# A change to a kernel

A Trainium2 kernel in Tile for eight cores. Each change is traced through the code before it is run; then its result is given, and at the end why.

## The inputs

From the reference program:

~~~python
D_MODEL = 1024
BATCH = 1
SEQ = 1024
DEPTH = 2
GRID_W = 64
CTX_LEN = 256
EPS = 1e-6
F_GROUPS = 4
F_GDIM = 64
F_WIDTH = F_GROUPS * F_GDIM
NA_HEADS = 8
HEAD_DIM = 64
NA_WIDTH = NA_HEADS * HEAD_DIM
NA_WIN_R = 8
NA_WIN_C = 16
ATTN_SCALE = HEAD_DIM ** -0.5
ROPE_BASE = 10000.0
ROPE_HALF = HEAD_DIM // 2
ROPE_PER_AXIS = HEAD_DIM // 4
CONV_WIDTH = 256
CONV_K = 3
N_BRANCH = 3
COL_F = 0
COL_Q = COL_F + F_WIDTH
COL_K = COL_Q + NA_WIDTH
COL_V = COL_K + NA_WIDTH
COL_CX = COL_V + NA_WIDTH
COL_CB = COL_CX + CONV_WIDTH
COL_CC = COL_CB + CONV_WIDTH
COL_G = COL_CC + CONV_WIDTH
IN_WIDTH = COL_G + N_BRANCH * D_MODEL
N_EXPERTS = 16
N_GROUPS = 4
EXPERTS_PER_GROUP = N_EXPERTS // N_GROUPS
TOPK_GROUPS = 1
TOP_K = 2
D_EXPERT = 512
MOE_BLOCK = 128
kernel_name = 'hybrid_fourier_na_conv_grouped_moe_dit'
_drawn_inputs = setup_float32
def setup_float32(seed: int = 0) -> dict:
    key = jax.random.key(0)
    ks = jax.random.split(key, 24)
    D = D_MODEL
    def nrm(k, shape, scale):
        return jax.random.normal(k, shape, jnp.float32) * scale
    return {
        'x': nrm(ks[0], (BATCH, SEQ, D), 1.0),
        'c': nrm(ks[1], (BATCH, D), 1.0),
        'ctx': nrm(ks[2], (BATCH, CTX_LEN, D), 1.0),
        'c_ctx': nrm(ks[3], (D,), 1.0),
        'ada_w': nrm(ks[4], (DEPTH, D, 6 * D), 0.5 * D ** -0.5),
        'ada_b': nrm(ks[5], (DEPTH, 6 * D), 0.02),
        'norm1_g': 1.0 + nrm(ks[6], (DEPTH, D), 0.05),
        'w_in': nrm(ks[7], (DEPTH, D, IN_WIDTH), D ** -0.5),
        'qn_g': 1.0 + nrm(ks[8], (DEPTH, HEAD_DIM), 0.05),
        'kn_g': 1.0 + nrm(ks[9], (DEPTH, HEAD_DIM), 0.05),
        'rpb': nrm(ks[10], (DEPTH, NA_HEADS, 2 * NA_WIN_R - 1, 2 * NA_WIN_C - 1), 0.2),
        'conv_w': nrm(ks[11], (DEPTH, CONV_K, CONV_WIDTH), CONV_K ** -0.5),
        'w_f': nrm(ks[12], (DEPTH, F_WIDTH, D), F_WIDTH ** -0.5),
        'w_na': nrm(ks[13], (DEPTH, NA_WIDTH, D), NA_WIDTH ** -0.5),
        'w_cv': nrm(ks[14], (DEPTH, CONV_WIDTH, D), CONV_WIDTH ** -0.5),
        'w_o': nrm(ks[15], (DEPTH, D, D), D ** -0.5),
        'norm2_g': 1.0 + nrm(ks[16], (DEPTH, D), 0.05),
        'router_w': nrm(ks[17], (D, N_EXPERTS), D ** -0.5),
        'router_b': nrm(ks[18], (N_EXPERTS,), 0.01),
        'w1': nrm(ks[19], (DEPTH, N_EXPERTS, D, D_EXPERT), D ** -0.5),
        'w3': nrm(ks[20], (DEPTH, N_EXPERTS, D, D_EXPERT), D ** -0.5),
        'w2': nrm(ks[21], (DEPTH, N_EXPERTS, D_EXPERT, D), D_EXPERT ** -0.5),
    }
def setup_float32(seed=0):
    import zlib
    import numpy as np
    out = dict(_drawn_inputs(seed))
    spreads = {}
    factors = {'qn_g': 5.909, 'kn_g': 5.512, 'rpb': 6.499}
    for name, (base, spread) in spreads.items():
        noise = np.random.default_rng([zlib.crc32(name.encode()), seed]).standard_normal(out[name].shape)
        drawn = base * np.exp(spread * noise) if base else spread * noise
        out[name] = __import__('jax').numpy.asarray(drawn.astype(out[name].dtype))
    for name, factor in factors.items():
        out[name] = (out[name] * factor).astype(out[name].dtype)
    return out
def setup_inputs():
    return {k: jnp.asarray(v).astype(jnp.bfloat16) for k, v in setup_float32(0).items()}
~~~

## The kernel

This version passes the check below. Parts that the changes do not touch are left out, as marked.

~~~python
import math
import numpy as np
import ml_dtypes
import concourse.bass as bass
import concourse.tile as tile
from concourse import mybir
BF = mybir.dt.bfloat16
F16 = mybir.dt.float16
F32 = mybir.dt.float32
U32 = mybir.dt.uint32
ACT = mybir.ActivationFunctionType
ALU = mybir.AluOpType
AX = mybir.AxisListType
RG = [list(range(8))]
W8 = ("core_a", "core_b", "hbm")
NEG = -1.0e30
EPS = 1e-6
D = 1024
KC = 8
def input_shard_spec():
    return {
        "x": (None, W8, None),
        "ctx": (None, W8, None),
        "ada_w": (None, None, W8),
        "ada_b": (None, W8),
        "rpb": (None, W8, None, None),
        "conv_w": (None, None, W8),
        "w1": (None, W8, None, None),
        "w3": (None, W8, None, None),
        "w2": (None, W8, None, None),
    }
def _perm():
    P = np.zeros((128, 128), np.float32)
    for b in (0, 64):
        for d in range(32):
            P[b + d, b + d + 32] = -1.0
            P[b + d + 32, b + d] = 1.0
    return P
def _consts():
# ... lines 40 to 54 left out
    C, S = np.cos(ang) / 8.0, np.sin(ang) / 8.0
# ... lines 56 to 61 left out
    pos = np.arange(1024)
    row = (pos // 64).astype(np.float64)
    col = (pos % 64).astype(np.float64)
    inv = 10000.0 ** (-np.arange(16) / 16.0)
    a = np.concatenate([row[:, None] * inv, col[:, None] * inv], -1)
    cosT = np.cos(a).T
    sinT = np.sin(a).T
    c["rope_c"] = np.tile(cosT, (4, 1)).astype(np.float32)
    c["rope_s"] = np.tile(sinT, (4, 1)).astype(np.float32)
# ... lines 71 to 85 left out
    c["rev16"] = np.tile((16.0 - np.arange(16))[None, :], (128, 1)).astype(np.float32)
# ... lines 87 to 104 left out
def kernel(tc, ins, outs):
    nc = tc.nc
    cst = {k: nc.inline_tensor(np.ascontiguousarray(v), name="cst_" + k) for k, v in _consts().items()}
    H2 = [nc.dram_tensor("h2all%d" % l, [1280, D], BF) for l in range(2)]
    YS = [nc.dram_tensor("ysend", [1280, D], BF)] * 2
    YR = [nc.dram_tensor("yrecv", [1280, D], BF)] * 2
    pid = nc.sync.partition_id()
    with tc.sbuf_pool(name="cp", bufs=1) as cp, \
            tc.sbuf_pool(name="wp", bufs=1) as wp, \
            tc.sbuf_pool(name="kp", bufs=1) as kp, \
            tc.tile_pool(name="psm", bufs=4, space=bass.MemoryType.PSUM) as psm, \
            tc.tile_pool(name="pss", bufs=2, space=bass.MemoryType.PSUM) as pss:
        def pm(shape=(128, 512), dt=F32):
            return psm.tile(list(shape), dt, tag="m", name="pm")
        def pst():
            return pss.tile([128, 1024], F32, tag="s", name="pst")
        rr = [0]
        def evac(out, in_):
            rr[0] += 1
            if rr[0] % 2:
                nc.vector.tensor_copy(out, in_)
            else:
                nc.scalar.activation(out, in_, ACT.Copy)
        DEP = mybir.DependencyInfo(mybir.DependencyClass.Sync, mybir.DependencyReason.DATA)
        ORD = mybir.DependencyInfo(mybir.DependencyClass.NoSync, mybir.DependencyReason.DATA)
        def gated(ins_, gate):
            if gate is not None:
                tc.add_manual_dep(ins_.ins, gate.ins.name, DEP, reason="gate")
            return ins_
        def table(name):
            return tc.keep_in_program_order(nc.scalar.preload_act_table_set(name))
        def behind(ins_, pre):
            tc.add_manual_dep(ins_.ins, pre.ins.name, ORD, reason="table")
            return ins_
        vec = kp.tile([68, 128], BF, name="vec")
# ... lines 140 to 143 left out
        mats = cp.tile([128, 4 * 128 + 64 + 128], BF, name="mats")
# ... lines 145 to 151 left out
        def load_ada(l):
            r = []
            for hh in range(2):
                t = wp.tile([128, KC, 384], BF, tag="wg", bufs=3, name="adaw")
                nc.sync.dma_start(out=t[:], in_=ins["ada_w"][l, :, 384 * hh:384 * hh + 384].rearrange("(a p) f -> p a f", p=128))
                r.append(t)
            return r
        adaw = load_ada(0)
        xr = kp.tile([128, D], BF, tag="xg", bufs=2, name="xr")
        nc.scalar.dma_start(out=xr[:], in_=ins["x"][0, :, :])
        cr = kp.tile([32, D], BF, tag="xg", bufs=2, name="cr")
# ... lines 163 to 168 left out
        rp = kp.tile([30, 31], BF, name="rp")
        nc.scalar.dma_start(out=rp[:], in_=ins["rpb"][:, 0, :, :].rearrange("l r c -> (l r) c"))
        def load_win(l):
            w = ins["w_in"]
            wqk = wp.tile([128, KC, 128], BF, tag="wqk", name="wqk")
            wrow = wp.tile([128, KC, 128], BF, tag="wrow", name="wrow")
            wcv = wp.tile([128, KC, 96], BF, tag="wcv", name="wcv")
            wff = wp.tile([128, KC, 64], BF, tag="wff", name="wff")
            def ld(dst, off, n):
                nc.sync.dma_start(out=dst, in_=w[l, :, bass.ds(off, n)].rearrange("(a p) f -> p a f", p=128))
# ... lines 179 to 185 left out
        def load_wg(l, g):
            r = []
            for pc in range(6):
                t = wp.tile([128, KC, 512], BF, tag="wg", bufs=3, name="wg")
                gated(nc.sync.dma_start(out=t[:], in_=ins["w_in"][l, :, 2560 + 512 * pc:3072 + 512 * pc].rearrange("(a p) f -> p a f", p=128)), g)
                r.append(t)
            return r
        W = load_win(0)
        t64 = cp.tile([64, 64], BF, name="t64")
        nc.sync.dma_start(out=t64[:], in_=cst["t64"][bass.ds(pid, 1), :, :].rearrange("a g m -> g (a m)"))
        rope_c = cp.tile([128, 1024], F32, name="rope_c")
        rope_s = cp.tile([128, 1024], F32, name="rope_s")
        perm = cp.tile([128, 128], F32, name="perm")
# ... lines 199 to 201 left out
        dfc = cp.tile([128, 2, 2, 256], BF, name="dfc")
        dft = cp.tile([128, 2, 8, 513], BF, name="dft")
        vals = cp.tile([128, 2, 10, 6], BF, name="vals")
        rev16 = cp.tile([128, 16], F32, name="rev16")
        rwt = cp.tile([128, KC, 16], BF, name="rwt")
        rbt = cp.tile([128, 16], BF, name="rbt")
        def late_consts(g):
            def ld(o, i):
                gated(nc.sync.dma_start(out=o, in_=i), g)
            ld(dft[:, 0], cst["dft_c"][:].rearrange("(a p) f -> p a f", p=128))
            ld(dft[:, 1], cst["dft_s"][:].rearrange("(a p) f -> p a f", p=128))
            for q in range(2):
                ld(dfc[:, q], cst["dfc"][q, :, :].rearrange("(a p) f -> p a f", p=128))
        def router_consts(g):
            def ld(o, i):
                gated(nc.sync.dma_start(out=o, in_=i), g)
            ld(vals[:].rearrange("p a b c -> p (a b c)"), cst["vals"][:])
            ld(rev16[:], cst["rev16"][:])
            ld(rwt[:], ins["router_w"][:, :].rearrange("(a p) f -> p a f", p=128))
            ld(rbt[:], ins["router_b"][:].unsqueeze(0).to_broadcast([128, 16]))
        iota = cp.tile([128, 512], F16, name="iota")
        nc.gpsimd.iota(iota[:], [[1, 512]], base=1, channel_multiplier=0, allow_small_or_imprecise_dtypes=True)
        pidx = cp.tile([128, 1], F32, name="pidx")
        nc.gpsimd.iota(pidx[:], [[1, 1]], base=0, channel_multiplier=1, allow_small_or_imprecise_dtypes=True)
        g4 = cp.tile([128, 2, 4], F32, name="g4")
        nc.gpsimd.iota(g4[:], [[0, 2], [1, 4]], base=0, channel_multiplier=0, allow_small_or_imprecise_dtypes=True)
        eps = cp.tile([128, 1], F32, name="eps")
        nc.vector.memset(eps[:], EPS)
        rst = cp.tile([128, 54], F32, name="rst")
# ... lines 231 to 235 left out
        vT = cp.tile([128, 68], F32, name="vT")
        nc.vector.tensor_copy(vT[:], tv[:])
        sc = cp.tile([128, KC, 2], BF, name="sc")
# ... lines 239 to 241 left out
        rpT = cp.tile([31, 30], BF, name="rpT")
        nc.vector.tensor_copy(rpT[:], tr[:])
        modall = cp.tile([128, 2, 48, 2], F32, name="modall")
        def mods(l, aw):
# ... lines 246 to 251 left out
            mo = kp.tile([128, 6, 2], F32, tag="mo", name="mo")
# ... lines 253 to 258 left out
        xT = cp.tile([128, KC, 160], F32, name="xT")
# ... lines 260 to 268 left out
        coef = cp.tile([128, 2, 2, 2, KC], F32, name="coef")
        g1h = cp.tile([128, 2, KC, 2], F32, name="g1h")
        def coefs(l):
            for w in range(2):
                for v in range(2):
                    nc.vector.scalar_tensor_tensor(
                        coef[:, l, w, v, :], modall[:, l, 24 * w + 8:24 * w + 16, v], 1.0,
                        vT[:, 16 + 16 * w + 8 * l:24 + 16 * w + 8 * l], ALU.add, ALU.mult)
            nc.vector.tensor_scalar(g1h[:, l], modall[:, l, 16:24, :], 0.5, None, ALU.mult)
        coefs(0)
        def norm_mod(l, w, T, out):
            sq = kp.tile([128, KC, 160], BF, tag="send", name="sq")
# ... lines 281 to 286 left out
            rs = kp.tile([128, 160], F32, tag="rs", name="rs")
            behind(nc.scalar.activation(rs[:, 0:T], ps[:, 0:T], ACT.Ln, bias=eps[:]), pre)
            nc.scalar.activation(rs[:, 0:T], rs[:, 0:T], ACT.Exp, scale=-0.5)
            xn = kp.tile([128, KC, 160], F32, tag="t5", name="xn")
            nc.vector.tensor_tensor(xn[:, :, 0:T], xT[:, :, 0:T], rs[:, 0:T].unsqueeze(1).to_broadcast([128, KC, T]), ALU.mult)
            for k in range(KC):
                for v, (a, b) in enumerate(((0, 128), (128, 160))):
                    if b > T:
                        continue
                    A = coef[:, l, w, v, k:k + 1]
                    B = modall[:, l, 24 * w + k, v:v + 1]
# ... lines 298 to 301 left out
        for l in range(2):
            last = l == 1
            wqk, wrow, wcv, wff = W
            Bt = kp.tile([128, 16, 64], BF, tag="Bt", name="Bt")
            nc.gpsimd.memset(Bt[:], NEG)
            pb = pst()
            for kc in range(64):
# ... lines 309 to 316 left out
            Bi = kp.tile([128, 9, 64], BF, tag="Bi", name="Bi")
# ... lines 318 to 325 left out
            wfT = kp.tile([64, KC, 128], BF, tag="wfT", name="wfT")
# ... lines 327 to 331 left out
            gain = kp.tile([128, 1], F32, tag="gain", name="gain")
            nc.vector.tensor_copy(gain[64:128, :], vT[64:128, 66 + l:67 + l])
            nc.vector.tensor_scalar(gain[0:64, :], vT[0:64, 66 + l:67 + l], 0.125, None, ALU.mult)
            ho = kp.tile([128, KC, 160], BF, tag="ho", name="ho")
            norm_mod(l, 0, 160, ho)
            hall = kp.tile([128, 8, KC, 160], BF, tag="hall", name="hall")
# ... lines 338 to 342 left out
            hctx = kp.tile([128, KC, 8, 32], BF, tag="hT1", name="hctx")
# ... lines 344 to 348 left out
            wbr = wp.tile([128, 8, D], BF, tag="wbr", name="wbr")
# ... lines 350 to 356 left out
            wo = wp.tile([128, KC, D], BF, tag="wo", name="wo")
            gated(nc.sync.dma_start(out=wo[:], in_=ins["w_o"][l, :, :].rearrange("(a p) f -> p a f", p=128)), g_hall)
            if l == 0:
                router_consts(g_hall)
                zt = kp.tile([128, D], BF, tag="yo", bufs=2, name="zt")
                nc.gpsimd.memset(zt[:], 0.0)
                gated(nc.sync.dma_start(out=YS[l][:, :].rearrange("(a p) f -> p a f", p=128),
                                        in_=zt[:].unsqueeze(1).to_broadcast([128, 10, D])), g_hall)
            wA = wp.tile([128, 2, KC, 512], BF, tag="wA", name="wA")
            gated(nc.sync.dma_start(out=wA[:, 0], in_=ins["w1"][l, 0, :, :].rearrange("(a p) f -> p a f", p=128)), g_hall)
            gated(nc.sync.dma_start(out=wA[:, 1], in_=ins["w3"][l, 0, :, :].rearrange("(a p) f -> p a f", p=128)), g_hall)
            def hblk(blk, k):
                if blk < 2:
                    return hall[:, 4 * blk:4 * blk + 4, k, 0:128]
                return hctx[:, k].rearrange("p r t -> p (r t)")
            T = 128 if last else 160
            tg = kp.tile([128, KC, 3, 160], BF, tag="tg", name="tg")
            def gate_unit(u_):
                pc, h2_ = u_ // 2, u_ % 2
                b, hf = pc // 2, pc % 2
                ps = pm((128, 2, 160))
                for q in range(2):
                    cidx = 2 * h2_ + q
                    for k in range(KC):
                        nc.tensor.matmul(ps[:, q, 0:T], lhsT=wg[pc][:, k, cidx * 128:cidx * 128 + 128], rhs=ho[:, k, 0:T],
                                         start=(k == 0), stop=(k == KC - 1))
                m0 = 4 * hf + 2 * h2_
                nc.scalar.activation(tg[:, m0:m0 + 2, b, 0:T], ps[:, :, 0:T], ACT.Tanh, scale=0.5)
            gdone = [0]
            def gates(upto):
                while gdone[0] < min(upto, 12):
                    gate_unit(gdone[0])
                    gdone[0] += 1
# ... lines 390 to 392 left out
            qT = kp.tile([128, 1280], BF, tag="qT", name="qT")
            kT = kp.tile([128, 1280], BF, tag="kT", name="kT")
            kL = kp.tile([64, 1280], BF, tag="kL", name="kL")
            preq = table("natural_log_exp_and_others")
            for blk in (2, 0, 1):
                N = 512 if blk < 2 else 256
# ... lines 399 to 402 left out
                sq = kp.tile([128, 512], BF, tag="qsq", name="qsq")
# ... lines 404 to 406 left out
                rs = kp.tile([128, 512], F32, tag="xg", bufs=2, name="qrs")
                behind(nc.scalar.activation(rs[:, 0:N], p2[:, 0:N], ACT.Ln, bias=eps[:]), preq)
                nc.scalar.activation(rs[:, 0:N], rs[:, 0:N], ACT.Exp, scale=-0.5)
                qn = kp.tile([128, 512], F32, tag="qn", name="qn")
                nc.vector.scalar_tensor_tensor(qn[:, 0:N], ps[:, 0:N], gain[:], rs[:, 0:N], ALU.mult, ALU.mult)
                if blk < 2:
                    p3 = pm()
                    nc.tensor.matmul(p3[:], lhsT=perm[:], rhs=qn[:], start=True, stop=True)
                    t1 = kp.tile([128, 512], F32, tag="yo", bufs=2, name="qt1")
                    nc.vector.tensor_tensor(t1[:], p3[:], rope_s[:, o:o + 512], ALU.mult)
                    t2 = kp.tile([128, 512], F32, tag="yo", bufs=2, name="qt2")
                    nc.gpsimd.tensor_tensor(t2[:], qn[:], rope_c[:, o:o + 512], ALU.mult)
                    nc.vector.tensor_tensor(qn[:], t1[:], t2[:], ALU.add)
                cs = slice(o, o + N)
# ... lines 421 to 425 left out
            vab = kp.tile([128, 10, 128], BF, tag="vab", name="vab")
# ... lines 427 to 433 left out
            cdg = kp.tile([32, 3, 32], BF, tag="cdg", name="cdg")
            for q in range(3):
                nc.vector.tensor_scalar(cdg[:, q, :], ident[0:32, 0:32], vT[0:32, 60 + 3 * l + q:61 + 3 * l + q], None, ALU.mult)
            ux = kp.tile([32, 1026], BF, tag="hT0", name="ux")
            uc = kp.tile([32, 258], BF, tag="uc", name="uc")
            for u_ in (ux, uc):
                n = u_.shape[1]
                nc.gpsimd.memset(u_[:, 0:1], 0.0)
                nc.gpsimd.memset(u_[:, n - 1:n], 0.0)
            cb = kp.tile([32, 1280], BF, tag="cb", name="cb")
            send = kp.tile([128, 8, 160], BF, tag="send", name="send")
            for blk in range(2 if last else 3):
                N = 512 if blk < 2 else 256
# ... lines 447 to 449 left out
                ccs = kp.tile([32, 512], F32, tag="xg", bufs=2, name="ccs")
# ... lines 451 to 475 left out
            fo = kp.tile([32, 512], F32, tag="wfT", name="fo")
            nc.scalar.activation(fo[:], po[0:32, :], ACT.Copy)
            fT = kp.tile([32, 1024], BF, tag="fT", name="fT")
# ... lines 479 to 489 left out
            else:
                nc.gpsimd.memset(send[:, :, 128:160], 0.0)
            def softmax_pv(S, K, blocks, dst):
                nm = kp.tile([128, 1], F32, tag="nm", bufs=2, name="nm")
                nc.vector.tensor_reduce(nm[:], S[:, 0:K], axis=AX.X, op=ALU.max, negate=True)
                pr = kp.tile([128, 832], BF, tag="pr", bufs=2, name="pr")
                ls = kp.tile([128, 1], F32, tag="ls", bufs=2, name="ls")
                nc.scalar.activation(pr[:, 0:K], S[:, 0:K], ACT.Exp, bias=nm[:], accum_out=ls[:])
                rl = kp.tile([128, 1], F32, tag="rl", bufs=2, name="rl")
                nc.vector.reciprocal(rl[:], ls[:])
                nc.vector.tensor_scalar(pr[:, 0:K], pr[:, 0:K], rl[:], None, ALU.mult)
                tp = pm((128, 8, 128), BF)
                PT = kp.tile([128, 7, 128], BF, tag="PT", bufs=2, name="PT")
                for n_, (c0, wd, vt) in enumerate(blocks):
                    nc.tensor.transpose(tp[0:wd, n_, :], pr[:, c0:c0 + wd], ident)
                nf = sum(1 for b_ in blocks if b_[1] == 128)
                evac(PT[:, 0:nf, :], tp[:, 0:nf, :])
                if nf < len(blocks):
                    evac(PT[0:64, nf, :], tp[0:64, nf, :])
                po_ = pm((128, 128))
                for n_, (c0, wd, vt) in enumerate(blocks):
                    nc.tensor.matmul(po_[0:64, :], lhsT=vab[0:wd, vt, 0:64], rhs=PT[0:wd, n_, :],
                                     start=(n_ == 0), stop=(n_ == len(blocks) - 1))
                if len(dst.shape) == 3:
# ... lines 514 to 516 left out
            def scores(out, q0, kk, n, bias=None):
                nc.tensor.matmul(out, lhsT=qT[:, q0:q0 + 128], rhs=kT[:, kk:kk + n], start=True, stop=False)
                if bias is not None:
                    nc.tensor.matmul(out, lhsT=ident, rhs=bias, start=False, stop=False)
                nc.tensor.matmul(out, lhsT=qT[0:64, q0:q0 + 128], rhs=kL[:, kk:kk + n], start=False, stop=True)
            if not last:
                for jc in range(2):
                    S = pst()
                    scores(S[:, 0:256], 1024 + 128 * jc, 1024, 256)
                    softmax_pv(S, 256, [(0, 128, 8), (128, 128, 9)], send[0:64, 4 * jc:4 * jc + 4, 128:160])
                    gates(jc + 1)
            rs0 = [0, 0, 0, 2, 4, 6, 8, 8]
            off = [7, 5, None, None, None, None, 3, 1]
            for i in range(8):
                S = pst()
                k0 = rs0[i] * 64
                inner = off[i] is None
                b0 = Bif[:, 0:512] if inner else Btf[:, off[i] * 64:off[i] * 64 + 512]
                scores(S[:, 0:512], 128 * i, k0, 512, b0)
                K = 512
                blocks = [(128 * n_, 128, rs0[i] // 2 + n_) for n_ in range(4)]
                if inner:
                    scores(S[:, 512:576], 128 * i, k0 + 512, 64, Bif[:, 512:576])
                    K = 576
                scores(S[:, K:K + 256], 128 * i, 1024, 256)
                blocks += [(K, 128, 8), (K + 128, 128, 9)]
                if inner:
                    blocks.append((512, 64, rs0[i] // 2 + 4))
                softmax_pv(S, K + 256, blocks, send[0:64, i, 0:128])
                gates(2 + (10 * (i + 1)) // 8)
            recv = kp.tile([128, 8, 160], BF, tag="qT", name="recv")
            with tc.collective(replica_groups=RG, shared_outs=[recv[:]], sems=1) as cc:
                inc = cc.remote_dma_broadcast_einops(recv[:], send[:], remote_sem=cc.sems[0],
                                                     rearrange="R (c l) S t -> S (R l) c t", sizes=dict(l=16))
                cc.wait_inc(cc.sems[0], inc, acquire=[recv[:]])
            if not last:
                mods(1, load_ada(1))
                coefs(1)
            mT = kp.tile([128, KC, 160], BF, tag="kT", name="mT")
            cr_ = ((4, 5), (0, 1, 2, 3), (6, 7))
            for m in range(KC):
                ps = pm((128, 3, 160))
                for b in range(3):
                    for n_, c_ in enumerate(cr_[b]):
                        nc.tensor.matmul(ps[:, b, 0:T], lhsT=wbr[:, c_, m * 128:m * 128 + 128], rhs=recv[:, c_, 0:T],
                                         start=(n_ == 0), stop=(n_ == len(cr_[b]) - 1))
                pr_ = kp.tile([128, 3, 160], BF, tag="prd", bufs=2, name="prd")
                nc.vector.scalar_tensor_tensor(pr_[:, :, 0:T], tg[:, m, :, 0:T], 1.0, ps[:, :, 0:T], ALU.add, ALU.mult)
                nc.vector.tensor_tensor(pr_[:, 0, 0:T], pr_[:, 0, 0:T], pr_[:, 1, 0:T], ALU.add)
                nc.vector.tensor_tensor(mT[:, m, 0:T], pr_[:, 0, 0:T], pr_[:, 2, 0:T], ALU.add)
            for n in range(KC):
                ps = pm((128, 160))
                for k in range(KC):
                    nc.tensor.matmul(ps[:, 0:T], lhsT=wo[:, k, n * 128:n * 128 + 128], rhs=mT[:, k, 0:T], start=(k == 0), stop=(k == KC - 1))
                nc.vector.scalar_tensor_tensor(xT[:, n, 0:128], ps[:, 0:128], g1h[:, l, n, 0:1], xT[:, n, 0:128], ALU.mult, ALU.add)
                if not last:
                    nc.vector.scalar_tensor_tensor(xT[:, n, 128:160], ps[:, 128:160], g1h[:, l, n, 1:2], xT[:, n, 128:160], ALU.mult, ALU.add)
            if not last:
                W = load_win(1)
            h2T = kp.tile([128, KC, 160], BF, tag="ho", name="h2T")
            norm_mod(l, 1, T, h2T)
            slt = table("silu_and_others")
            tr_ = pm((128, KC, 128), BF)
            for k in range(KC):
                nc.tensor.transpose(tr_[:, k, :], h2T[:, k, 0:128], ident)
            h2r = kp.tile([128, D], BF, tag="yo", bufs=2, name="h2r")
            evac(h2r[:], tr_[:].rearrange("p a b -> p (a b)"))
            if not last:
                tr2 = pm((128, KC, 128), BF)
                for k in range(KC):
                    nc.tensor.transpose(tr2[0:32, k, :], h2T[:, k, 128:160], ident)
                h2c = kp.tile([32, D], BF, tag="yo", bufs=2, name="h2c")
                evac(h2c[:], tr2[0:32].rearrange("p a b -> p (a b)"))
            lg = pm((128, 2, 16))
            for k in range(KC):
                nc.tensor.matmul(lg[:, 0, :], lhsT=h2T[:, k, 0:128], rhs=rwt[:, k, :], start=(k == 0), stop=(k == KC - 1))
            s = kp.tile([128, 2, 16], F32, tag="rs_s", name="rs_s")
            nc.vector.memset(s[:], 0.0)
            behind(nc.scalar.activation(s[:, 0, :], lg[:, 0, :], ACT.Tanh, scale=0.5), slt)
            if not last:
                for k in range(KC):
                    nc.tensor.matmul(lg[0:32, 1, :], lhsT=h2T[:, k, 128:160], rhs=rwt[:, k, :], start=(k == 0), stop=(k == KC - 1))
                nc.scalar.activation(s[0:32, 1, :], lg[0:32, 1, :], ACT.Tanh, scale=0.5)
            V = nc.vector
            def rt_(shape, nm_):
                return kp.tile(shape, F32, tag="r_" + nm_, name="r_" + nm_)
            V.tensor_scalar(s[:], s[:], 0.5, 0.5, ALU.mult, ALU.add)
            sb = rt_([128, 2, 16], "sb")
            V.tensor_tensor(sb[:], s[:], rbt[:].unsqueeze(1).to_broadcast([128, 2, 16]), ALU.add)
            sv = sb[:].rearrange("p a (g e) -> p a g e", e=4)
            hi1, hi2, lo1, lo2 = (rt_([128, 2, 4], q) for q in ("hi1", "hi2", "lo1", "lo2"))
            V.tensor_tensor(hi1[:], sv[:, :, :, 0], sv[:, :, :, 1], ALU.max)
            V.tensor_tensor(lo1[:], sv[:, :, :, 0], sv[:, :, :, 1], ALU.min)
            V.tensor_tensor(hi2[:], sv[:, :, :, 2], sv[:, :, :, 3], ALU.max)
            V.tensor_tensor(lo2[:], sv[:, :, :, 2], sv[:, :, :, 3], ALU.min)
            V.tensor_tensor(lo1[:], lo1[:], lo2[:], ALU.max)
            V.tensor_tensor(lo2[:], hi1[:], hi2[:], ALU.min)
            V.tensor_tensor(lo1[:], lo1[:], lo2[:], ALU.max)
            V.tensor_tensor(hi1[:], hi1[:], hi2[:], ALU.max)
            V.tensor_tensor(hi1[:], hi1[:], lo1[:], ALU.add)
            gx = rt_([128, 2], "gx")
            gm = rt_([128, 2, 4], "gm")
            V.tensor_reduce(gx[:], hi1[:], axis=AX.X, op=ALU.max)
            V.tensor_tensor(gm[:], hi1[:], gx[:].unsqueeze(2).to_broadcast([128, 2, 4]), ALU.is_equal)
            V.tensor_tensor(lo2[:], gm[:], rev16[:, 0:4].unsqueeze(1).to_broadcast([128, 2, 4]), ALU.mult)
            V.tensor_reduce(gx[:], lo2[:], axis=AX.X, op=ALU.max)
            V.tensor_tensor(gm[:], lo2[:], gx[:].unsqueeze(2).to_broadcast([128, 2, 4]), ALU.is_equal)
            gb = gm[:].unsqueeze(3).to_broadcast([128, 2, 4, 4])
            pen = rt_([128, 2, 4], "pen")
            V.tensor_scalar(pen[:], gm[:], -1.0, 1.0e30, ALU.add, ALU.mult)
            sm = rt_([128, 2, 16], "sm")
            smv = sm[:].rearrange("p a (g e) -> p a g e", e=4)
            V.tensor_tensor(smv, sv, gb, ALU.mult)
            V.tensor_tensor(smv, smv, pen[:].unsqueeze(3).to_broadcast([128, 2, 4, 4]), ALU.add)
            k1 = rt_([128, 2, 16], "k1")
            k2 = rt_([128, 2, 16], "k2")
            tmp = rt_([128, 2, 16], "tmp")
            def top1(kk):
                V.tensor_reduce(gx[:], sm[:], axis=AX.X, op=ALU.max)
                V.tensor_tensor(kk[:], sm[:], gx[:].unsqueeze(2).to_broadcast([128, 2, 16]), ALU.is_equal)
                V.tensor_tensor(tmp[:], kk[:], rev16[:].unsqueeze(1).to_broadcast([128, 2, 16]), ALU.mult)
                V.tensor_reduce(gx[:], tmp[:], axis=AX.X, op=ALU.max)
                V.tensor_tensor(kk[:], tmp[:], gx[:].unsqueeze(2).to_broadcast([128, 2, 16]), ALU.is_equal)
            top1(k1)
            V.scalar_tensor_tensor(sm[:], k1[:], -1.0e30, sm[:], ALU.mult, ALU.add)
            top1(k2)
            V.tensor_tensor(k1[:], k1[:], k2[:], ALU.add)
            V.tensor_tensor(k1[:], k1[:], s[:], ALU.mult)
            V.tensor_reduce(gx[:], k1[:], axis=AX.X, op=ALU.add)
            V.reciprocal(gx[:], gx[:])
            V.tensor_tensor(k1[:], k1[:], gx[:].unsqueeze(2).to_broadcast([128, 2, 16]), ALU.mult)
            pay = rt_([128, 2, 8, 2], "pay")
            V.memset(pay[:], 0.0)
            for a in range(1 if last else 2):
                V.tensor_copy(pay[:, a, :, :], k1[:, a, :].rearrange("p (s e) -> p s e", e=2))
            gi = rt_([128, 2], "gi")
            V.tensor_tensor(pen[:], gm[:], g4[:], ALU.mult)
            V.tensor_reduce(gi[:], pen[:], axis=AX.X, op=ALU.add)
            ridx = kp.tile([128, 2, 2], U32, tag="ridx", name="ridx")
            rif = rt_([128, 2, 2], "rif")
            for a in range(2):
                V.scalar_tensor_tensor(rif[:, a, 0:1], gi[:, a:a + 1], 2.0 * T, pidx[:], ALU.mult, ALU.add)
                if a:
                    V.tensor_scalar(rif[:, a, 0:1], rif[:, a, 0:1], 128.0, None, ALU.add)
                V.tensor_scalar(rif[:, a, 1:2], rif[:, a, 0:1], float(T), None, ALU.add)
            V.tensor_copy(ridx[:], rif[:])
            sel = rt_([128, 2, 2], "sel")
            for a in range(2):
                V.tensor_reduce(sel[:, a, :], k1[:, a, :].rearrange("p (g q e) -> p q g e", q=2, e=2), axis=AX.XY, op=ALU.add)
            V.tensor_scalar(sel[:], sel[:], 0.0, None, ALU.is_gt)
            dgm = kp.tile([128, 2, 2, 128], BF, tag="dgm", name="dgm")
            for a in range(1 if last else 2):
                for q in range(2):
                    nc.gpsimd.tensor_scalar(dgm[:, a, q, :], ident, sel[:, a, q:q + 1], None, ALU.mult)
            J = 8 if last else 10
            NT = 8 * T
            Hv = H2[l][0:NT, :].rearrange("(r t) f -> r t f", r=8)
            rt = kp.tile([128, 10, 2], F32, tag="rt", name="rt")
            with tc.collective(replica_groups=RG, shared_outs=[H2[l][:], rt[:]], sems=2) as cc:
                inc = cc.remote_dma_broadcast_einops(Hv[:, 0:128, :], h2r[:], remote_sem=cc.sems[0], repeat="R p f -> S R p f")
                if not last:
                    inc += cc.remote_dma_broadcast_einops(Hv[:, 128:160, :], h2c[:], remote_sem=cc.sems[0], repeat="R p f -> S R p f")
                inc2 = cc.remote_dma_broadcast_einops(rt[:, 0:8, :], pay[:, 0], remote_sem=cc.sems[1], rearrange="R p S f -> S p R f")
                if not last:
                    inc2 += cc.remote_dma_broadcast_einops(rt[:, 8:10, :], pay[0:32, 1], remote_sem=cc.sems[1],
                                                           rearrange="R (c l) S f -> S (R l) c f", sizes=dict(l=16))
                cc.wait_inc(cc.sems[1], inc2, acquire=[rt[:]])
                cc.wait_inc(cc.sems[0], inc, acquire=[H2[l][:]])
            M = rt_([128, 3, J], "M%d" % J)
            V.tensor_scalar(M[:, 0, :], rt[:, 0:J, 0], 0.0, None, ALU.is_gt)
            V.tensor_scalar(M[:, 2, :], rt[:, 0:J, 1], 0.0, None, ALU.is_gt)
            V.tensor_tensor(M[:, 1, :], M[:, 0, :], M[:, 2, :], ALU.mult)
            V.tensor_tensor(M[:, 0, :], M[:, 0, :], M[:, 1, :], ALU.subtract)
            V.tensor_tensor(M[:, 2, :], M[:, 2, :], M[:, 1, :], ALU.subtract)
            cum = rt_([128, 3, J], "cum%d" % J)
            rv = rst[:, 0:30] if J == 10 else rst[:, 30:54]
            V.tensor_tensor_scan(cum[:].rearrange("p c j -> p (c j)"), rv, M[:].rearrange("p c j -> p (c j)"), 0.0, ALU.mult, ALU.add)
            rsb = kp.tile([128, 3], BF, tag="rsb", name="rsb")
            V.tensor_copy(rsb[:], cum[:, :, J - 1])
            pb2 = pm((128, 2, 3))
            nc.tensor.matmul(pb2[:, 0, :], lhsT=triu, rhs=rsb[:], start=True, stop=True)
            nc.tensor.matmul(pb2[:, 1, :], lhsT=ones, rhs=rsb[:], start=True, stop=True)
            tot = rt_([128, 3], "tot")
            V.tensor_tensor_scan(tot[:], rst[:, 1:4], pb2[:, 1, :], 0.0, ALU.mult, ALU.add)
            base = rt_([128, 3], "base")
            V.tensor_copy(base[:, 0:1], pb2[:, 0, 0:1])
            V.scalar_tensor_tensor(base[:, 1:3], tot[:, 0:2], 1024.0, pb2[:, 0, 1:3], ALU.mult, ALU.add)
            V.tensor_tensor(cum[:], cum[:], base[:].unsqueeze(2).to_broadcast([128, 3, J]), ALU.add)
            V.tensor_tensor(cum[:], cum[:], M[:], ALU.mult)
            pos = rt_([128, 10], "pos")
            V.tensor_reduce(pos[:, 0:J], cum[:].rearrange("p c j -> p j c"), axis=AX.X, op=ALU.add)
            cnt = kp.tile([128, 4], mybir.dt.int32, tag="cnt", name="cnt")
            ctf = rt_([128, 4], "ctf")
            V.tensor_scalar(ctf[:, 0:2], tot[:, 1:3], 1024.0, 96.0, ALU.mult, ALU.max)
            V.tensor_scalar(ctf[:, 0:2], ctf[:, 0:2], 512.0, None, ALU.min)
            V.tensor_scalar(ctf[:, 2:3], tot[:, 2:3], 1024.0, None, ALU.mult)
            V.tensor_copy(cnt[:, 0:3], ctf[:, 0:3])
            vl = kp.tile([128, 10, 6], BF, tag="vl", name="vl")
            nc.gpsimd.tensor_copy(vl[:, 0:J, :], vals[:, l, 0:J, :])
            nc.gpsimd.tensor_copy(vl[:, 0:J, 2:4], rt[:, 0:J, 0:2])
            hts = []
            for e in range(2):
                hT = kp.tile([128, 4, 512], BF, tag="hT%d" % e, name="hT")
                nc.gpsimd.memset(hT[:], 0.0)
                hts.append(hT)
            def slots(b0, nb):
                n = nb * 128
                oh = kp.tile([128, 10, n], BF, tag="hall", name="oh")
                for j in range(J):
                    V.tensor_scalar(oh[:, j, :], iota[:, 0:n], float(b0 * 128), pos[:, j:j + 1], ALU.add, ALU.is_equal)
                pv = pm((128, 4, 6))
                for b in range(nb):
                    for j in range(J):
                        nc.tensor.matmul(pv[:, b, :], lhsT=oh[:, j, b * 128:b * 128 + 128], rhs=vl[:, j, :], start=(j == 0), stop=(j == J - 1))
                sl = rt_([128, 4, 6], "sl")
                V.tensor_copy(sl[:, 0:nb], pv[:, 0:nb])
                idf = rt_([128, 4, 2], "idf")
                V.scalar_tensor_tensor(idf[:, 0:nb, 0], sl[:, 0:nb, 0], 8.0, sl[:, 0:nb, 1], ALU.mult, ALU.add)
                V.tensor_scalar(idf[:, 0:nb, 1], sl[:, 0:nb, 4], -8192.0, 8192.0, ALU.mult, ALU.add)
                V.tensor_tensor(idf[:, 0:nb, 1], idf[:, 0:nb, 1], idf[:, 0:nb, 0], ALU.add)
                idx = kp.tile([128, 4, 2], U32, tag="idx", name="idx")
                V.tensor_copy(idx[:, 0:nb], idf[:, 0:nb])
                return sl, idx
            xtag = ("qT", "kT", "vab", "qn")
            def gather(idx, nb):
                xgT = kp.tile([128, KC, 512], BF, tag="tg", name="xgT")
                xgs = []
                for b in range(nb):
                    xg = kp.tile([128, D], BF, tag=xtag[b], name="xg")
                    nc.gpsimd.indirect_dma_start(out=xg[:], out_offset=None, in_=H2[l][0:NT, :],
                                                 in_offset=bass.IndirectOffsetOnAxis(ap=idx[:, b, 0:1], axis=0))
                    xgs.append(xg)
                for b in range(nb):
                    tq = pm((128, KC, 128), BF)
                    for k in range(KC):
                        nc.tensor.transpose(tq[:, k, :], xgs[b][:, k * 128:k * 128 + 128], ident)
                    g_ = nc.vector.tensor_copy(xgT[:, 0:4, b * 128:b * 128 + 128], tq[:, 0:4, :])
                    nc.scalar.activation(xgT[:, 4:8, b * 128:b * 128 + 128], tq[:, 4:8, :], ACT.Copy)
                return xgT, g_
            def ffn1(xgT, n, shp=None):
                for e in range(2):
                    def v(ap, eng):
                        return ap if shp is None else ap.shape_from_register(shp[e][eng][0])
                    def o(ins_, eng):
                        if shp is not None:
                            tc.add_manual_dep(ins_.ins, shp[e][eng][1].ins.name, ORD, reason="shape")
                    for f in range(4):
                        pa, pb_ = pm(), pm()
                        for w_, p_ in ((w1t, pa), (w3t, pb_)):
                            for k in range(KC):
                                o(nc.tensor.matmul(v(p_[:, 0:n], 0), lhsT=w_[e][:, k, f * 128:f * 128 + 128],
                                                   rhs=v(xgT[:, k, 0:n], 0), start=(k == 0), stop=(k == KC - 1)), 0)
                        sg = kp.tile([128, 512], BF, tag="sg", bufs=2, name="sg")
                        o(nc.scalar.activation(v(sg[:, 0:n], 1), v(pa[:, 0:n], 1), ACT.Silu), 1)
                        V.tensor_tensor(hts[e][:, f, 0:n], pb_[:, 0:n], sg[:, 0:n], ALU.mult)
            def ffn2(b, sl, idx):
                yo = kp.tile([128, D], BF, tag="yo", bufs=2, name="yo")
                ya = kp.tile([128, D], F32, tag="t5", name="ya")
                for e in range(2):
                    py = pst()
                    for hf in range(2):
                        for f in range(4):
                            nc.tensor.matmul(py[:, hf * 512:hf * 512 + 512], lhsT=hts[e][:, f, b * 128:b * 128 + 128],
                                             rhs=w2t[e][:, f, hf * 512:hf * 512 + 512], start=(f == 0), stop=(f == 3))
                    if e == 0:
                        nc.scalar.activation(ya[:], py[:], ACT.Copy, scale=sl[:, b, 2:3])
                    else:
                        V.scalar_tensor_tensor(yo[:], py[:], sl[:, b, 3:4], ya[:], ALU.mult, ALU.add)
                nc.gpsimd.indirect_dma_start(out=YS[l][0:NT, :], out_offset=bass.IndirectOffsetOnAxis(ap=idx[:, b, 1:2], axis=0),
                                             in_=yo[:], in_offset=None, bounds_check=NT - 1, oob_is_err=False)
            sl, idx = slots(0, 4)
            xgT, g_x = gather(idx, 4)
            wB = wp.tile([128, 2, KC, 512], BF, tag="wbr", name="wB")
            wC = wp.tile([128, 2, 4, D], BF, tag="wo", name="wC")
            w1t, w3t, w2t = [wA[:, 0], wB[:, 0]], [wA[:, 1], wB[:, 1]], [wC[:, 0], wC[:, 1]]
            gated(nc.sync.dma_start(out=wB[:, 0], in_=ins["w1"][l, 1, :, :].rearrange("(a p) f -> p a f", p=128)), g_x)
            gated(nc.sync.dma_start(out=wB[:, 1], in_=ins["w3"][l, 1, :, :].rearrange("(a p) f -> p a f", p=128)), g_x)
            for e in range(2):
                gated(nc.sync.dma_start(out=wC[:, e], in_=ins["w2"][l, e, :, :].rearrange("(a p) f -> p a f", p=128)), g_x)
            if not last:
                wg = load_wg(1, g_x)
            ET = mybir.EngineType
            ffn1(xgT, 512)
            for b in range(4):
                ffn2(b, sl, idx)
            creg = nc.values_load(cnt[0:1, 2:3], min_val=0, max_val=NT)
            with tc.If(creg > 512):
                for bb in range(4, NT // 128):
                    sl_, idx_ = slots(bb, 1)
                    xgT_, _ = gather(idx_, 1)
                    ffn1(xgT_, 128)
                    ffn2(0, sl_, idx_)
            with tc.collective(replica_groups=RG, shared_outs=[YR[l][:]], sems=1) as cc:
                inc = cc.remote_dma_broadcast_einops(
                    YR[l][0:NT, :].rearrange("(r t) f -> r t f", r=8), YS[l][0:NT, :].rearrange("(r t) f -> r t f", r=8),
                    remote_sem=cc.sems[0], rearrange="R S t f -> S R t f")
                cc.wait_inc(cc.sems[0], inc, acquire=[YR[l][:]])
            for a in range(1 if last else 2):
                n = 128 if a == 0 else 32
                yg = []
                for q in range(2):
                    y_ = kp.tile([128, D], BF, tag=xtag[2 * a + q], name="yg")
                    nc.gpsimd.indirect_dma_start(out=y_[0:n, :], out_offset=None, in_=YR[l][0:NT, :],
                                                 in_offset=bass.IndirectOffsetOnAxis(ap=ridx[0:n, a, q:q + 1], axis=0))
                    yg.append(y_)
                for k4 in range(2):
                    ps = pm((128, 4, 128))
                    for k in range(4):
                        kk = 4 * k4 + k
                        for q in range(2):
                            nc.tensor.matmul(ps[:, k, 0:n], lhsT=yg[q][0:n, kk * 128:kk * 128 + 128], rhs=dgm[0:n, a, q, 0:n],
                                             start=(q == 0), stop=(q == 1))
                    for k in range(4):
                        kk = 4 * k4 + k
                        o = 128 * a
                        V.scalar_tensor_tensor(xT[:, kk, o:o + n], ps[:, k, 0:n], modall[:, l, 40 + kk, a:a + 1], xT[:, kk, o:o + n], ALU.mult, ALU.add)
        xb = kp.tile([128, KC, 128], BF, tag="yo", bufs=2, name="xb")
        nc.vector.tensor_copy(xb[:], xT[:, :, 0:128])
        tf = pm((128, KC, 128), BF)
        for k in range(KC):
            nc.tensor.transpose(tf[:, k, :], xb[:, k, :], ident)
        orow = kp.tile([128, D], BF, tag="yo", bufs=2, name="orow")
        nc.vector.tensor_copy(orow[:], tf[:].rearrange("p a b -> p (a b)"))
        oall = kp.tile([128, 8, D], BF, tag="hall", name="oall")
        with tc.collective(replica_groups=RG, shared_outs=[oall[:]], sems=1) as cc:
            inc = cc.remote_dma_broadcast_einops(oall[:], orow[:], remote_sem=cc.sems[0], repeat="R p f -> S p R f")
            cc.wait_inc(cc.sems[0], inc, acquire=[oall[:]])
        nc.sync.dma_start(out=outs[0][0, :, :].rearrange("(r p) f -> p r f", p=128), in_=oall[:])
~~~

## The check

Each version is built for the chip and then run in the instruction-level simulator with its race detector on. The run must end, and the outputs must be finite and agree with the reference within bounds. A version can fail by a data race, a semaphore race, a deadlock, NaN or inf, wrong values, a read of memory that it has not written, or a refusal by the build. The simulator fills memory that was never written with NaN and refuses most reads of bytes that still belong to an earlier tile. Tile gives a tile its slot at its first write; tiles of one tag take their slots in the order in which the code first writes them, while other ready work may be reordered; a deadlock over slots is found when the kernel is built.

## Change 1, to the kernel above

~~~diff
--- before.py
+++ after.py
@@ -719,6 +719,23 @@
                 hT = kp.tile([128, 4, 512], BF, tag="hT%d" % e, name="hT")
                 nc.gpsimd.memset(hT[:], 0.0)
                 hts.append(hT)
+            ET = mybir.EngineType
+            shp = []
+            for e in range(2):
+                nv = nc.values_load(cnt[0:1, e:e + 1], engines=[ET.PE, ET.Activation], min_val=96, max_val=512)
+                regs = []
+                for eng in (nc.tensor, nc.scalar):
+                    sr = eng.shape_register(2 * l + e)
+                    regs.append((sr, eng.move_shape([sr], [[(1, nv)]])))
+                shp.append(regs)
+            sgz = []
+            for e in range(2):
+                row = []
+                for q in range(2):
+                    sg_ = kp.tile([128, 512], BF, tag=("pr", "PT")[e], bufs=2, name="sgz")
+                    nc.gpsimd.memset(sg_[:], 0.0)
+                    row.append(sg_)
+                sgz.append(row)
             def slots(b0, nb):
                 n = nb * 128
                 oh = kp.tile([128, 10, n], BF, tag="hall", name="oh")
@@ -766,7 +783,7 @@
                             for k in range(KC):
                                 o(nc.tensor.matmul(v(p_[:, 0:n], 0), lhsT=w_[e][:, k, f * 128:f * 128 + 128],
                                                    rhs=v(xgT[:, k, 0:n], 0), start=(k == 0), stop=(k == KC - 1)), 0)
-                        sg = kp.tile([128, 512], BF, tag="sg", bufs=2, name="sg")
+                        sg = sgz[e][f % 2]
                         o(nc.scalar.activation(v(sg[:, 0:n], 1), v(pa[:, 0:n], 1), ACT.Silu), 1)
                         V.tensor_tensor(hts[e][:, f, 0:n], pb_[:, 0:n], sg[:, 0:n], ALU.mult)
             def ffn2(b, sl, idx):
@@ -795,8 +812,7 @@
                 gated(nc.sync.dma_start(out=wC[:, e], in_=ins["w2"][l, e, :, :].rearrange("(a p) f -> p a f", p=128)), g_x)
             if not last:
                 wg = load_wg(1, g_x)
-            ET = mybir.EngineType
-            ffn1(xgT, 512)
+            ffn1(xgT, 512, shp)
             for b in range(4):
                 ffn2(b, sl, idx)
             creg = nc.values_load(cnt[0:1, 2:3], min_val=0, max_val=NT)
~~~

### Trace

1. The diff, in order.
 - Hunk 1, registers: `values_load` of `cnt[0:1, e:e+1]` on PE and Activation, bounded 96..512, then `shape_register(2 * l + e)` and `move_shape` on both engines.
 - Hunk 1, tiles: four `sgz` tiles [128, 512] BF, two in tag "pr" and two in tag "PT", zeroed by GpSimd.
 - Hunk 2: `sg` becomes `sgz[e][f % 2]`; tag "sg" goes.
 - Hunk 3: `ET` moves up, and the main call becomes `ffn1(xgT, 512, shp)`. The call inside `tc.If` stays static.

2. Is the count right for each expert? `M` has the classes e0 only (0), both (1) and e1 only (2). `tot` is a running sum over the classes, so `tot[:,1]` times 1024.0 is the number of tokens of expert 0 and `tot[:,2]` times 1024.0 the number of either. Expert 0's tokens take the first `cnt[0]` slots. Expert 1's tokens lie below `cnt[1]`. `ctf` clamps both to 96..512, matching `min_val` and `max_val`. `V.tensor_copy(cnt[:, 0:3], ctf[:, 0:3])` writes both loaded words first; word 3 is never read. This closes on those lines.

3. Are the shape registers distinct and loaded before use? The indices are 0 and 1 in layer 0, and 2 and 3 in layer 1. Each engine moves its own. `o(...)` adds an edge from every shaped matmul and activation to that engine's `move_shape`; these are same-engine orders. The shape `[(1, nv)]` gives one free dimension of step 1. `p_[:, 0:n]`, `xgT[:, k, 0:n]`, `sg[:, 0:n]` and `pa[:, 0:n]` all have one contiguous free dimension, so the form fits. The builder's exact treatment of the call is not printed.

4. Do the `sgz` tiles fit their slots? "pr" holds 832 BF, 1664 bytes, and "PT" 7*128 BF, 1792 bytes. An `sgz` tile needs 1024 bytes, so no space is added, and removing "sg" frees some. Each tag has bufs=2 and receives two tiles. Their predecessors are the last `softmax_pv` tiles, whose readers finish without needing `sgz`. In layer 1 the softmax tiles follow the last `ffn1` of layer 0. No slot cycle is visible.

5. Do the zeros survive? For e=0 the tiles are used at f=0,2 and f=1,3. Each activation writes columns 0..nv-1 with the same nv, so columns nv..511 remain zero. The f=2 activation rewrites a tile that the f=0 VectorE instruction reads; Tile tracks this write-after-read. Within the `If`, the static 128-column write comes after all four shaped uses. The `sg` operand therefore has defined bytes over all 512 columns.

6. The other operand of the multiply is `pb_`:
 `V.tensor_tensor(hts[e][:, f, 0:n], pb_[:, 0:n], sg[:, 0:n], ALU.mult)`.
 Here n = 512 and no `v(...)` wraps the read, so VectorE reads all 512 fp32 columns of the bank. The only writer of `pb_` is the shaped matmul, which writes columns 0..nv-1. Who writes nv..511 under the name `pb_`? No printed line does.

7. How large is nv? Layer 0 has 1280 tokens with two of sixteen experts each, 2560 assignments, about 160 per expert. A core owns two experts, so `cnt[0]` is near 160 and `cnt[1]` at most near 320 for an even load. Routing may be uneven, but all counts reaching 512 on all eight cores and in both layers is impossible: that would need at least 8*512 = 4096 expert-0 assignments, against 2560. Layer 1 has 2048. Some core thus has nv below 512 in the first `ffn1`.

8. What do those columns hold? `gather(idx, 4)` makes four `tq` tiles of 8*128 BF, 2048 bytes, each one whole bank. "m" has bufs=4, so all four banks have just been filled by finite bf16 transposes. At e=0, f=0, `pa` and `pb_` take two of these banks. With nv=160 the matmuls write 640 bytes per partition; the other 1408 bytes of `pb_` are still `tq` data.

9. Could the first matmul's `start` flag cover them? The Trainium skill's PSUM page states that the first matmul of a group clears has_written bits over the bank, not data, and unwritten bytes keep their old contents, readable by VectorE. So the columns remain the earlier tile's bytes.

10. Would the arithmetic be harmed? A pair of finite bf16 values read as one fp32 is finite, since the upper half carries the exponent. Zero times that is zero. Columns past expert 0's count also get weight zero through `sl`. On silicon the product would be correct, so wrong values and NaN close.

11. Does the zero close the read itself? No: the check refuses most reads of bytes that still belong to an earlier tile, and a zero factor does not excuse this one. Later trips are the same: at f=1 to 3 and at e=1 the rotating banks are rewritten only up to nv, and the tail columns stay `tq` bytes. The one way out is that the tracking counts the shaped matmul as writing its full static extent; no printed line shows this.

12. Remaining places. ACT reads `pa` only to nv, within what PE wrote. GpSimd's memsets touch SBUF only. `hts` is written in full before `ffn2`. The DVE read of `pb_` is ordered after the PE group that writes the same tile, so no race or bank conflict shows.

13. Weighing. Counts, registers, slots and zeros all close. The one open access is the full-width VectorE read of `pb_` after a write of nv columns, met at the first e, f trip of layer 0 on any core with fewer than 512 tokens. The forecast is a refused read of another tile's bytes. The remaining doubt is whether the tracking follows the register's extent.

Verdict before the run: it reads memory that it has not written, or goes out of bounds (chance of passing: 35 in 100).

### Result

The version read memory that it had not written, or went out of bounds.

~~~text
concourse.bass_interp.WorkerFailure: Worker process crashed during simulation: 1 (exit code 1), 2 (exit code 1), 3 (exit code 1), 4 (exit code 1), 5 (exit code 1), 6 (exit code 1), 7 (exit code 1), 8 (exit code 1)
Worker 1 raised RuntimeError: Attempt to read data for psum tensor pm_1980 (id: 101) accessed memory that's potentially conflicting with
- pm_1928 (line 118, id: 97)
(The other workers' errors are in this exception's `raised`, and on stderr.)
~~~

## Trying a fix

Steps 6 to 11 found it: `pm_1980` is the `pb_` tile whose columns past nv the 512-wide VectorE multiply reads, and `pm_1928`, to which line 118 and id 97 belong, is the earlier tile whose bytes remain in that bank. TensorE must define all 512 columns of `pb_`.

~~~diff
--- before.py
+++ after.py
@@ -782,6 +782,9 @@
                         for w_, p_ in ((w1t, pa), (w3t, pb_)):
                             for k in range(KC):
-                                o(nc.tensor.matmul(v(p_[:, 0:n], 0), lhsT=w_[e][:, k, f * 128:f * 128 + 128],
-                                                   rhs=v(xgT[:, k, 0:n], 0), start=(k == 0), stop=(k == KC - 1)), 0)
+                                out_, rhs_ = p_[:, 0:n], xgT[:, k, 0:n]
+                                if p_ is pa or 0 < k < KC - 1:
+                                    out_, rhs_ = v(out_, 0), v(rhs_, 0)
+                                o(nc.tensor.matmul(out_, lhsT=w_[e][:, k, f * 128:f * 128 + 128],
+                                                   rhs=rhs_, start=(k == 0), stop=(k == KC - 1)), 0)
                         sg = sgz[e][f % 2]
                         o(nc.scalar.activation(v(sg[:, 0:n], 1), v(pa[:, 0:n], 1), ACT.Silu), 1)
~~~

The first and last matmuls into `pb_` now write all 512 columns; the six between accumulate only up to nv. Every used column still gets all eight terms. The tail holds a finite partial sum, because `xgT` is filled over 512 columns, and `sgz` zeros it. ScalarE reads `pa` only to nv. No tile or register is added. The remaining risks are the tracking of a group of mixed widths and a fault that the crash hid. Chance of passing: 82 in 100.

The patched version passed the check.

The run confirms that full-width first and last matmuls define the tail of `pb_`, and that the check accepts a group of mixed widths; the patched version was not run on a chip. This cures the fault. It gives up the cut for two of the eight matmuls into each `pb_`. No other printed place needs mending. One sentence of the cause is too strong: "TensorE must define all 512 columns". Reading `pb_` only to nv would also do.

## Why change 1 failed

The deciding rule is the checker's refusal of an earlier tile's bytes, from the stated check and the message: most reads, this VectorE multiply's among them, must stay within what was written under the tile's own name. Before the change, `ffn1(xgT, 512)` wrote all 512 columns of `pb_` ahead of the same multiply.

On a chip the stale columns are the transposes' bf16 pairs. If these are finite, as fp32 they are finite too, and `sgz` holds zero there, so the product is zero: only the checker objects. The PSUM page says unwritten bytes keep old data.

The trace in hindsight. The cause was reached. Step 6 decided it by asking who writes columns nv to 511 of `pb_`; steps 7 to 9 and 11 hold and carried it to the refusal.

The result settles step 13's doubt, "whether the tracking follows the register's extent": the tail was not counted as written. On step 3's open line, the first run shows that the builder accepted the shaped calls, since the simulation started; the patched version's pass shows that the shaped calls it keeps give values within bounds. The lines left out of `softmax_pv` did not bear on the finding. No second fault showed.

To carry over. When a matmul's output is cut to a register-held width, check that every reader of that PSUM tile stays within the columns written under the tile's own name, by that matmul or by another writer; a zero in the other factor makes the result right where the stale bytes are finite, but does not stop the checker from refusing the read.
